# A change to a kernel

A Trainium2 kernel in Tile. Each change is traced through the code before it is run; then its result is given, and at the end why.

## The reference

~~~python
import jax, jax.numpy as jnp
from jax import lax
import numpy as np
D_MODEL = 2048
BATCH = 1
SEQ = 256
DEPTH = 2
CHUNK = 64
N_MIXERS = 2
EPS = 1e-6
GLA_HEADS = 4
GLA_DK = D_MODEL // 2
GLA_DV = D_MODEL
GLA_DK_HEAD = GLA_DK // GLA_HEADS
GLA_DV_HEAD = GLA_DV // GLA_HEADS
GLA_GATE_RANK = 16
GLA_TAU = 16.0
GLA_IN = 2 * GLA_DK + 2 * GLA_DV + GLA_GATE_RANK
SGU_WIDTH = D_MODEL
SGU_BLOCK = 128
SGU_GROUPS = 8
SGU_GROUP_DIM = SGU_WIDTH // SGU_GROUPS
SGU_IN = 3 * SGU_WIDTH
N_GLA_LAYERS = (DEPTH + 1) // 2
N_SGU_LAYERS = DEPTH // 2
kernel_name = "hybrid_gla_sgu_sandwich_trunk"
def rmsnorm(x, gain):
    xf = x.astype(jnp.float32)
    y = xf * lax.rsqrt(jnp.mean(xf * xf, axis=-1, keepdims=True) + EPS)
    return (y * gain.astype(jnp.float32)).astype(x.dtype)
def gla_mixer(h, w_in, w_gate2, b_gate, o_gain, w_out):
    B, S, _ = h.shape
    nc = S // CHUNK
    proj = h @ w_in
    q, k, v, g, glr = jnp.split(
        proj, [GLA_DK, 2 * GLA_DK, 2 * GLA_DK + GLA_DV, 2 * GLA_DK + 2 * GLA_DV], axis=-1)
    log_a = jax.nn.log_sigmoid((glr @ w_gate2 + b_gate).astype(jnp.float32)) / GLA_TAU
    def to_chunks(t, dh):
        return t.astype(jnp.float32).reshape(B, nc, CHUNK, GLA_HEADS, dh).transpose(1, 0, 3, 2, 4)
    qc = to_chunks(q, GLA_DK_HEAD) * (GLA_DK_HEAD ** -0.5)
    kc = to_chunks(k, GLA_DK_HEAD)
    vc = to_chunks(v, GLA_DV_HEAD)
    la = to_chunks(log_a, GLA_DK_HEAD)
    bcum = jnp.cumsum(la, axis=3)
    b_end = bcum[:, :, :, -1:, :]
    k_dec = kc * jnp.exp(b_end - bcum)
    decay = jnp.exp(b_end[:, :, :, 0, :])
    def step(state, xs):
        q_i, k_i, v_i, d_i = xs
        state = state * d_i[..., None] + jnp.einsum('bhck,bhcv->bhkv', k_i, v_i)
        return state, jnp.einsum('bhck,bhkv->bhcv', q_i, state)
    s0 = jnp.zeros((B, GLA_HEADS, GLA_DK_HEAD, GLA_DV_HEAD), jnp.float32)
    _, o = lax.scan(step, s0, (qc, k_dec, vc, decay))
    o = o.transpose(1, 0, 3, 2, 4).reshape(B, S, GLA_HEADS, GLA_DV_HEAD)
    o = o * lax.rsqrt(jnp.mean(o * o, axis=-1, keepdims=True) + EPS)
    o = o.reshape(B, S, GLA_DV) * o_gain.astype(jnp.float32)
    o = o.astype(h.dtype) * jax.nn.silu(g)
    return o @ w_out
def sgu_mixer(h, w_in, ln_gain, ln_bias, w_spatial, b_spatial, w_out):
    B, S, _ = h.shape
    nb = S // SGU_BLOCK
    proj = h @ w_in
    u, v, g = jnp.split(proj, 3, axis=-1)
    u = jax.nn.gelu(u)
    vf = jax.nn.gelu(v).astype(jnp.float32)
    mu = jnp.mean(vf, axis=-1, keepdims=True)
    var = jnp.mean(jnp.square(vf - mu), axis=-1, keepdims=True)
    vn = (vf - mu) * lax.rsqrt(var + EPS) * ln_gain.astype(jnp.float32) + ln_bias.astype(jnp.float32)
    vn = vn.reshape(B, nb, SGU_BLOCK, SGU_GROUPS, SGU_GROUP_DIM)
    pos_chunk = jnp.arange(SGU_BLOCK) // CHUNK
    mask = pos_chunk[:, None] >= pos_chunk[None, :]
    ws = jnp.where(mask[None], w_spatial, 0).astype(jnp.float32)
    vs = jnp.einsum('gij,bnjgd->bnigd', ws, vn) \
        + b_spatial.astype(jnp.float32).T[None, None, :, :, None]
    vs = vs.reshape(B, S, SGU_WIDTH).astype(h.dtype)
    return (u * vs * jax.nn.silu(g)) @ w_out
def setup_inputs(seed: int = 0) -> dict:
    key = jax.random.key(seed)
    ks = jax.random.split(key, 15)
    f32 = jnp.float32
    nrm = lambda k, shape, scale: jax.random.normal(k, shape, f32) * scale
    return {
        "x": nrm(ks[0], (BATCH, SEQ, D_MODEL), 1.0),
        "norm_pre": 1.0 + nrm(ks[1], (DEPTH, D_MODEL), 0.02),
        "norm_post": 1.0 + nrm(ks[2], (DEPTH, D_MODEL), 0.02),
        "gla_w_in": nrm(ks[3], (N_GLA_LAYERS, D_MODEL, GLA_IN), D_MODEL ** -0.5),
        "gla_w_gate2": nrm(ks[4], (N_GLA_LAYERS, GLA_GATE_RANK, GLA_DK), GLA_GATE_RANK ** -0.5),
        "gla_b_gate": nrm(ks[5], (N_GLA_LAYERS, GLA_DK), 0.1),
        "gla_o_gain": 1.0 + nrm(ks[6], (N_GLA_LAYERS, GLA_DV), 0.02),
        "gla_w_out": nrm(ks[7], (N_GLA_LAYERS, GLA_DV, D_MODEL), GLA_DV ** -0.5),
        "sgu_w_in": nrm(ks[8], (N_SGU_LAYERS, D_MODEL, SGU_IN), D_MODEL ** -0.5),
        "sgu_ln_gain": 1.0 + nrm(ks[9], (N_SGU_LAYERS, SGU_WIDTH), 0.02),
        "sgu_ln_bias": nrm(ks[10], (N_SGU_LAYERS, SGU_WIDTH), 0.02),
        "sgu_w_spatial": nrm(ks[11], (N_SGU_LAYERS, SGU_GROUPS, SGU_BLOCK, SGU_BLOCK), SGU_BLOCK ** -0.5),
        "sgu_b_spatial": 1.0 + nrm(ks[12], (N_SGU_LAYERS, SGU_GROUPS, SGU_BLOCK), 0.1),
        "sgu_w_out": nrm(ks[13], (N_SGU_LAYERS, SGU_WIDTH, D_MODEL), SGU_WIDTH ** -0.5),
    }
def reference(x, norm_pre, norm_post, gla_w_in, gla_w_gate2, gla_b_gate, gla_o_gain,
              gla_w_out, sgu_w_in, sgu_ln_gain, sgu_ln_bias, sgu_w_spatial, sgu_b_spatial,
              sgu_w_out):
    for i in range(DEPTH):
        h = rmsnorm(x, norm_pre[i])
        j = i // N_MIXERS
        if i % N_MIXERS == 0:
            y = gla_mixer(h, gla_w_in[j], gla_w_gate2[j], gla_b_gate[j], gla_o_gain[j], gla_w_out[j])
        else:
            y = sgu_mixer(h, sgu_w_in[j], sgu_ln_gain[j], sgu_ln_bias[j], sgu_w_spatial[j],
                          sgu_b_spatial[j], sgu_w_out[j])
        x = x + rmsnorm(y, norm_post[i])
    return x
_drawn_inputs = setup_inputs
def setup_inputs(seed=0):
    import zlib
    import numpy as np
    out = dict(_drawn_inputs(seed))
    spreads = {}
    factors = {}
    for name, (base, spread) in spreads.items():
        noise = np.random.default_rng([zlib.crc32(name.encode()), seed]).standard_normal(out[name].shape)
        drawn = base * np.exp(spread * noise) if base else spread * noise
        out[name] = __import__('jax').numpy.asarray(drawn.astype(out[name].dtype))
    for name, factor in factors.items():
        out[name] = (out[name] * factor).astype(out[name].dtype)
    return out
~~~

## The kernel

This version passes the check below.

~~~python
from contextlib import ExitStack
import concourse.bass as bass
import concourse.tile as tile
from concourse import mybir
from concourse.masks import make_identity
from concourse._compat import with_exitstack
F32 = mybir.dt.float32
F32R = mybir.dt.float32r
BF16 = mybir.dt.bfloat16
AF = mybir.ActivationFunctionType
ALU = mybir.AluOpType
PSUM = bass.MemoryType.PSUM
P = 128
EPS = 1e-6
CHUNK = 64
HEADS = 4
RANK = 16
TAU = 16.0
GROUPS = 8
KC = 2
LAG = 4
AHEAD = 4
WARM = 16
SLOTS = 22
RAWS = 4
SPLITS = 6
@with_exitstack
def trunk(
    ctx: ExitStack,
    tc: tile.TileContext,
    x: bass.AP,
    norm_pre: bass.AP,
    norm_post: bass.AP,
    gla_w_in: bass.AP,
    gla_w_gate2: bass.AP,
    gla_b_gate: bass.AP,
    gla_o_gain: bass.AP,
    gla_w_out: bass.AP,
    sgu_w_in: bass.AP,
    sgu_ln_gain: bass.AP,
    sgu_ln_bias: bass.AP,
    sgu_w_spatial: bass.AP,
    sgu_b_spatial: bass.AP,
    sgu_w_out: bass.AP,
    out: bass.AP,
):
    nc = tc.nc
    D = x.shape[2]
    KT = D // P
    NT = x.shape[1] // P
    DK = D // 2
    NJ = DK // P
    JH = NJ // HEADS
    DV = D // HEADS
    GD = D // GROUPS
    xf = x[0]
    of = out[0]
    C = CHUNK
    S4 = [P, 4, NT * P]
    const = ctx.enter_context(tc.tile_pool(name="const", bufs=1))
    slots = ctx.enter_context(tc.tile_pool(name="slots", bufs=SLOTS))
    wraw = ctx.enter_context(tc.tile_pool(name="wraw", bufs=RAWS))
    wsp = ctx.enter_context(tc.tile_pool(name="wsp", bufs=SPLITS))
    gains = ctx.enter_context(tc.tile_pool(name="gains", bufs=3))
    work = ctx.enter_context(tc.tile_pool(name="work", bufs=5))
    stat = ctx.enter_context(tc.tile_pool(name="stat", bufs=1))
    acc = ctx.enter_context(tc.tile_pool(name="acc", bufs=4, space=PSUM))
    tps = ctx.enter_context(tc.tile_pool(name="tps", bufs=2, space=PSUM))
    aux = ctx.enter_context(tc.tile_pool(name="aux", bufs=2, space=PSUM))
    def small(name, n=1):
        return stat.tile([P, n], F32, name=name, tag=name)
    def slot(shape, dtype, name):
        return slots.tile(shape, dtype, name=name, tag="slot")
    def w512(name, dtype=F32):
        return work.tile([P, 512], dtype, name=name, tag="w512")
    def load(parts, c):
        w = sum(n for _, _, n in parts)
        raw = wraw.tile([P, KC, w], F32, name="raw", tag="raw")
        at = 0
        for src, c0, n in parts:
            nc.sync.dma_start(
                raw[:, :, at : at + n],
                src[c * KC * P : (c + 1) * KC * P, c0 : c0 + n].rearrange("(a p) n -> p a n", p=P),
            )
            at += n
        return raw
    def split(raw):
        shape = [P, KC, raw.shape[2]]
        hi = wsp.tile(shape, F32R, name="whi", tag="whi")
        lo = wsp.tile(shape, F32R, name="wlo", tag="wlo")
        nc.scalar.copy(hi, raw)
        nc.vector.tensor_tensor(lo, raw, hi.bitcast(F32), op=ALU.subtract)
        return hi, lo
    NS = KT // KC
    class Stream:
        def __init__(self, groups, boundaries):
            self.groups = groups
            self.steps = [(g, c) for g in range(len(groups)) for c in range(NS)]
            self.raw, self.split, self.ps, self.live = {}, {}, {}, []
            n = len(self.steps)
            self.order = []
            i = 0
            turns = [b * NS + d for b in boundaries for d in (-LAG, 0) if b * NS + d < n]
            while i < n:
                m = LAG if i in turns else 1
                self.order += [(i + d, t) for t in range(NT) for d in range(m)]
                i += m
        def load(self, i):
            if i < len(self.steps) and i not in self.raw:
                g, c = self.steps[i]
                self.raw[i] = load(self.groups[g]["parts"], c)
        def fetch(self, i):
            if i < len(self.steps) and i not in self.split:
                self.load(i)
                self.split[i] = split(self.raw[i])
        def start(self, gen):
            if gen is not None:
                self.live.append([0, gen])
        def advance(self):
            for e in list(self.live):
                if e[0] > 0:
                    e[0] -= 1
                    continue
                try:
                    e[0] = (next(e[1]) or 1) - 1
                except StopIteration:
                    self.live.remove(e)
        def part(self, i, t):
            g, c = self.steps[i]
            grp = self.groups[g]
            w = sum(n for _, _, n in grp["parts"])
            if c == 0:
                self.ps[g, t] = acc.tile([P, 512], F32, name="acc", tag="acc")
            pt = self.ps[g, t][:, :w]
            ah, al = grp["lhs"]()
            sl = slice(t * P, (t + 1) * P)
            wh, wl = self.split[i]
            for k in range(KC):
                kt = c * KC + k
                xh, xl = ah[kt // 4][:, kt % 4, sl], al[kt // 4][:, kt % 4, sl]
                nc.tensor.matmul(pt, xh, wh[:, k, :], start=kt == 0, stop=False)
                nc.tensor.matmul(pt, xh, wl[:, k, :], start=False, stop=False)
                nc.tensor.matmul(pt, xl, wh[:, k, :], start=False, stop=kt == KT - 1)
            if t == 0 and c == 2 and "pre" in grp:
                self.start(grp["pre"]())
            if c == NS - 1:
                self.start(grp["done"](t, pt))
        def run(self):
            freed, at = 0, 0
            for i, t in self.order:
                self.part(i, t)
                self.advance()
                if t == NT - 1:
                    freed = i + 1
                at = max(at, i)
                for j in range(at + 1, min(at + AHEAD, freed + SPLITS - 1) + 1):
                    self.fetch(j)
            while self.live:
                self.advance()
    def split_T(dst, t, c, tp):
        ah, al = dst
        sl = slice(t * P, (t + 1) * P)
        nc.scalar.copy(ah[c][:, :, sl], tp)
        nc.vector.tensor_tensor(al[c][:, :, sl], tp, ah[c][:, :, sl].bitcast(F32), op=ALU.subtract)
    def transpose4(src):
        tp = tps.tile([P, 4, P], F32, name="tp", tag="tp")
        for k in range(4):
            nc.tensor.transpose(tp[:, k, :], src[:, k * P : (k + 1) * P], ident)
        return tp
    def new_T(name):
        return (
            [slot(S4, F32R, f"{name}h{c}") for c in range(4)],
            [slot(S4, F32R, f"{name}l{c}") for c in range(4)],
        )
    def rstd(sumsq, n, name):
        ms = small(name + "_ms")
        nc.vector.tensor_scalar(ms, sumsq, 1.0 / n, EPS, op0=ALU.mult, op1=ALU.add)
        r = small(name)
        nc.gpsimd.tensor_tensor(r, ms, mhalf, op=ALU.pow)
        return r
    def sumsq(src, dst):
        sq = work.tile([P, 512], BF16, name="sq", tag="sq", bufs=2)
        nc.scalar.activation(sq[:, : src.shape[1]], src, AF.Square, accum_out=dst)
    def row_rstd(src, name):
        ss = small(name + "_ss", 4)
        for c in range(4):
            sumsq(src[:, c * 512 : (c + 1) * 512], ss[:, c : c + 1])
        s1 = small(name + "_s1")
        nc.vector.reduce_sum(s1, ss, axis=mybir.AxisListType.X)
        return rstd(s1, D, name)
    def bcast(vecs, cs):
        g = gains.tile([P, 2, 512], F32, name="gb", tag="gb")
        for i, (v, c) in enumerate(zip(vecs, cs)):
            nc.sync.dma_start(
                g[:, i, :], v[c * 512 : (c + 1) * 512].unsqueeze(0).to_broadcast([P, 512])
            )
        return g
    xs = [const.tile([P, D], F32, name=f"x{t}", tag=f"x{t}") for t in range(NT)]
    vec = const.tile([24, P], F32, name="vec")
    nc.sync.dma_start(vec[0:16], norm_pre[0].rearrange("(a p) -> a p", p=P))
    nc.sync.dma_start(vec[16:24], sgu_b_spatial[0])
    def load_x(c):
        for t in range(NT):
            nc.sync.dma_start(
                xs[t][:, c * 512 : (c + 1) * 512],
                xf[t * P : (t + 1) * P, c * 512 : (c + 1) * 512],
            )
    ident = const.tile([P, P], F32, name="ident")
    make_identity(nc, ident)
    mhalf = const.tile([P, 1], F32, name="mhalf")
    nc.gpsimd.memset(mhalf, -0.5)
    U = const.tile([P, P + 2], F32, name="U")
    nc.gpsimd.memset(U, 0.0)
    for c in range(2):
        r = slice(c * C, (c + 1) * C)
        nc.gpsimd.memset(U[r, r], 1.0 / TAU)
        nc.gpsimd.affine_select(
            out=U[r, r], in_=U[r, r], pattern=[[-1, C]], compare_op=ALU.is_gt,
            fill=0.0, base=0, channel_multiplier=1,
        )
        nc.gpsimd.memset(U[r, P + c : P + c + 1], 1.0 / TAU)
    vecT = const.tile([P, 24], F32, name="vecT")
    gpre0 = vecT[:, 0:16]
    bsp = vecT[:, 16:24]
    hT = new_T("hT")
    def make_hT(c):
        for t in range(NT):
            tp = transpose4(xs[t][:, c * 512 : (c + 1) * 512])
            tmp = w512("ttmp").rearrange("p (a b) -> p a b", b=P)
            nc.vector.tensor_tensor(
                tmp, tp, gpre0[:, c * 4 : c * 4 + 4].unsqueeze(2).to_broadcast([P, 4, P]), op=ALU.mult
            )
            split_T(hT, t, c, tmp)
    W = gla_w_in[0]
    q0, k0, v0, g0, l0 = 0, DK, 2 * DK, 2 * DK + D, 2 * DK + 2 * D
    groups = []
    q, k, la, ek, kd, k2, qT = ([None] * 2 for _ in range(7))
    st = {}
    r0 = [None] * NT
    def q_done(i):
        def f(t, ps):
            if t == 0:
                q[i] = slot([P, NT, 512], F32, f"q{i}")
            if i == 0:
                r0[t] = row_rstd(xs[t], f"r0{t}")
            nc.vector.tensor_scalar(
                q[i][:, t, :], ps, r0[t], float((DK // HEADS) ** -0.5), op0=ALU.mult, op1=ALU.mult
            )
        return f
    for i in range(2):
        groups.append(dict(parts=[(W, q0 + i * 512, 512)], lhs=lambda: hT, done=q_done(i)))
    wg = [None]
    def pre_gate():
        wgr = slot([P, DK], F32, "wgr")
        nc.gpsimd.memset(wgr, 0.0)
        for b in range(4):
            nc.sync.dma_start(wgr[b * 32 : b * 32 + RANK], gla_w_gate2[0])
            nc.sync.dma_start(wgr[b * 32 + RANK : b * 32 + RANK + 1], gla_b_gate)
        wg[0] = slot([P, DK], F32R, "wg")
        yield 8
        nc.scalar.copy(wg[0], wgr)
        for b in (1, 3):
            bs = slice(b * 32, b * 32 + 32)
            nc.vector.tensor_tensor(wg[0][bs], wgr[bs], wg[0][bs].bitcast(F32), op=ALU.subtract)
    groups[1]["pre"] = pre_gate
    G = [const.tile([P, 4, 32], F32, name=f"G{t}", tag=f"G{t}") for t in range(NT)]
    GT = const.tile([P, NT * P], F32R, name="GT")
    for t in range(NT):
        nc.gpsimd.memset(G[t], 0.0)
        nc.gpsimd.memset(G[t][:, 0:2, RANK : RANK + 1], 1.0)
    eS = small("eS", NJ * 4).rearrange("p (j c) -> p j c", c=4)
    dE = small("dE", NJ * 4).rearrange("p (j c) -> p j c", c=4)
    dX = small("dX", NJ * 2).rearrange("p (j c) -> p j c", c=2)
    def gates(t):
        gp = aux.tile([P, 512], F32, name="gp", tag="aux")
        nc.tensor.transpose(gp[:, 0:P], G[t].rearrange("p b n -> p (b n)"), ident)
        nc.vector.tensor_copy(GT[:, t * P : (t + 1) * P], gp[:, 0:P])
        yield 2
        for c in range(2):
            if t == 0:
                la[c] = slot([P, NT, 512], F32, f"la{c}")
                ek[c] = slot(S4, F32, f"ek{c}")
            zp = aux.tile([P, 512], F32, name="zp", tag="aux")
            nc.tensor.matmul(
                zp, GT[:, t * P : (t + 1) * P], wg[0][:, c * 512 : (c + 1) * 512], start=True, stop=True
            )
            za = w512("za")
            nc.scalar.activation(za, zp, AF.Abs)
            nc.scalar.activation(za, za, AF.Exp, scale=-1.0)
            nc.scalar.activation(za, za, AF.Ln, bias=1.0)
            nc.vector.scalar_tensor_tensor(la[c][:, t, :], zp, 0.0, za, op0=ALU.min, op1=ALU.subtract)
        yield 8
        for j0 in range(0, NJ, 2):
            sp = aux.tile([P, 2, P + 2], F32, name="sp", tag="aux")
            for i in range(2):
                j = j0 + i
                nc.tensor.matmul(
                    sp[:, i, :], la[j // 4][:, t, (j % 4) * P : (j % 4 + 1) * P], U, start=True, stop=True
                )
            jl = j0 % 4
            nc.scalar.activation(ek[j0 // 4][:, jl : jl + 2, t * P : (t + 1) * P], sp[:, :, 0:P], AF.Exp)
            nc.vector.tensor_copy(eS[:, j0 : j0 + 2, 2 * t : 2 * t + 2], sp[:, :, P : P + 2])
            yield 1
        nc.scalar.activation(dE[:, :, 2 * t : 2 * t + 2], eS[:, :, 2 * t : 2 * t + 2], AF.Exp)
        if t == 1:
            dS = small("dS", NJ)
            nc.vector.tensor_tensor(dS, eS[:, :, 2], eS[:, :, 3], op=ALU.add)
            nc.vector.tensor_copy(dX[:, :, 0], dE[:, :, 2])
            nc.scalar.activation(dX[:, :, 1], dS, AF.Exp)
    A = [None] * 2
    def keys(t):
        a, b = slice(t * P, t * P + C), slice(t * P + C, (t + 1) * P)
        tt = slice(t * P, (t + 1) * P)
        for c in range(2):
            js = slice(c * 4, c * 4 + 4)
            if t == 0:
                kd[c] = slot(S4, F32, f"kd{c}")
                k2[c] = slot(S4, F32, f"k2{c}")
                qT[c] = slot(S4, F32, f"qT{c}")
                A[c] = [slot([P, 2, 3 * P], F32R, f"A{c}{x}") for x in range(2)]
                for x in range(2):
                    nc.gpsimd.memset(A[c][x].bitcast(F32), 0.0)
            kp = transpose4(k[c][:, t, :])
            nc.vector.tensor_tensor(kd[c][:, :, tt], kp, ek[c][:, :, tt], op=ALU.mult)
            nc.gpsimd.tensor_copy(k2[c][:, :, b], kd[c][:, :, b])
            nc.vector.tensor_tensor(
                k2[c][:, :, a], kd[c][:, :, a],
                dE[:, js, 2 * t + 1 : 2 * t + 2].to_broadcast([P, 4, C]), op=ALU.mult,
            )
            qp = transpose4(q[c][:, t, :])
            nc.scalar.copy(qT[c][:, :, tt], qp)
            yield 1
            if t == 1:
                if c == 0:
                    st["qx"] = slot([P, NJ, P], F32, "qx")
                for e in range(2):
                    es = slice(e * C, (e + 1) * C)
                    nc.vector.tensor_tensor(
                        st["qx"][:, js, es], qT[c][:, :, P + e * C : P + (e + 1) * C],
                        dX[:, js, e : e + 1].to_broadcast([P, 4, C]), op=ALU.mult,
                    )
        if t == 1:
            yield 2
            yield from scores()
    def scores():
        for h in range(HEADS):
            sc = aux.tile([P, 512], F32, name="sc", tag="aux")
            for t in range(NT):
                o = t * P
                for jl in range(JH):
                    j = h * JH + jl
                    c, i = j // 4, j % 4
                    nc.tensor.matmul(
                        sc[0:C, o : o + C], kd[c][:, i, o : o + C], qT[c][:, i, o : o + C],
                        start=jl == 0, stop=jl == JH - 1,
                    )
                for jl in range(JH):
                    j = h * JH + jl
                    c, i = j // 4, j % 4
                    nc.tensor.matmul(
                        sc[:, o + C : o + P], k2[c][:, i, o : o + P], qT[c][:, i, o + C : o + P],
                        start=jl == 0, stop=jl == JH - 1,
                    )
            for jl in range(JH):
                j = h * JH + jl
                nc.tensor.matmul(
                    sc[:, 2 * P : 3 * P], k2[j // 4][:, j % 4, 0:P], st["qx"][:, j, :],
                    start=jl == 0, stop=jl == JH - 1,
                )
            ah, al = (A[h // 2][x][:, h % 2, :] for x in range(2))
            def views(a):
                v = a[:, 0 : 2 * P].rearrange("p (t s) -> p t s", s=P)
                return v[0:C, :, 0:C], v[:, :, C:P], a[:, 2 * P : 3 * P]
            for d, l, s in zip(views(ah), views(al), views(sc)):
                nc.scalar.copy(d, s)
                nc.vector.tensor_tensor(l, s, d.bitcast(F32), op=ALU.subtract)
            yield 1
    kcols = [(0, 336), (336, 344), (680, 344)]
    def k_done(i):
        c0, n = kcols[i]
        def f(t, ps):
            if t == 0 and i == 0:
                k[0] = slot([P, NT, 512], F32, "k0")
            if t == 0 and i == 1:
                k[1] = slot([P, NT, 512], F32, "k1")
            if i == 0:
                gf = small(f"gf{t}", RANK)
                nc.vector.tensor_scalar(gf, ps[:, n:], r0[t], None, op0=ALU.mult)
                ghr = stat.tile([P, RANK], F32R, name=f"ghr{t}", tag=f"ghr{t}")
                nc.vector.tensor_copy(ghr, gf)
                for b in (0, 1):
                    nc.vector.tensor_copy(G[t][:, b, 0:RANK], ghr.bitcast(F32))
                for b in (2, 3):
                    nc.vector.tensor_tensor(G[t][:, b, 0:RANK], gf, ghr.bitcast(F32), op=ALU.subtract)
            for c in range(2):
                a, b = max(c0, c * 512), min(c0 + n, (c + 1) * 512)
                if a < b:
                    nc.vector.tensor_scalar(
                        k[c][:, t, a - c * 512 : b - c * 512], ps[:, a - c0 : b - c0], r0[t], None, op0=ALU.mult
                    )
            yield 3
            if i == 0:
                yield from gates(t)
            if i == 2:
                yield from keys(t)
        return f
    for i, (c0, n) in enumerate(kcols):
        parts = [(W, k0 + c0, n)] + ([(W, l0, RANK)] if i == 0 else [])
        groups.append(dict(parts=parts, lhs=lambda: hT, done=k_done(i)))
    on = [None] * HEADS
    vh, vl = [None] * HEADS, [None] * HEADS
    def v_done(h):
        def f(t, ps):
            if t == 0:
                vh[h] = slot([P, NT, 512], F32R, f"vh{h}")
                vl[h] = slot([P, NT, 512], F32R, f"vl{h}")
                on[h] = slot([P, NT, 512], F32, f"on{h}")
            nc.scalar.activation(vh[h][:, t, :], ps, AF.Copy, scale=r0[t])
            nc.vector.scalar_tensor_tensor(
                vl[h][:, t, :], ps, r0[t], vh[h][:, t, :].bitcast(F32), op0=ALU.mult, op1=ALU.subtract
            )
            yield 4
            op = aux.tile([P, 512], F32, name="op", tag="aux")
            pairs = [(0, 0)] if t == 0 else [(2, 0), (1, 1)]
            ops = []
            for a, s in pairs:
                ah, al = (A[h // 2][x][:, h % 2, a * P : (a + 1) * P] for x in range(2))
                ops += [(ah, vh[h][:, s, :]), (ah, vl[h][:, s, :]), (al, vh[h][:, s, :])]
            for i, (a, b) in enumerate(ops):
                nc.tensor.matmul(op, a, b, start=i == 0, stop=i == len(ops) - 1)
            ss = small(f"oss{h}{t}")
            sumsq(op, ss)
            ro = rstd(ss, DV, f"ro{h}{t}")
            nc.vector.scalar_tensor_tensor(
                on[h][:, t, :], op, ro, st["og"][:, h % 2, :], op0=ALU.mult, op1=ALU.mult
            )
        return f
    def pre_gain(key, vecs, cs):
        def f():
            st[key] = bcast(vecs, cs)
        return f
    for h in range(HEADS):
        grp = dict(parts=[(W, v0 + h * DV, DV)], lhs=lambda: hT, done=v_done(h))
        if h % 2 == 0:
            grp["pre"] = pre_gain("og", [gla_o_gain[0]] * 2, [h, h + 1])
        groups.append(grp)
    def new_T4(key, c, name):
        if key not in st:
            st[key] = ([None] * 4, [None] * 4)
        st[key][0][c] = slot(S4, F32R, f"{name}h{c}")
        st[key][1][c] = slot(S4, F32R, f"{name}l{c}")
    def g_done(h):
        def f(t, ps):
            if t == 0:
                new_T4("ogT", h, "ogT")
            sg = w512("sg")
            nc.scalar.activation(sg, ps, AF.Silu, scale=r0[t])
            nc.vector.tensor_tensor(sg, on[h][:, t, :], sg, op=ALU.mult)
            yield 4
            split_T(st["ogT"], t, h, transpose4(sg))
        return f
    for h in range(HEADS):
        groups.append(dict(parts=[(W, g0 + h * DV, DV)], lhs=lambda: hT, done=g_done(h)))
    def out_groups(key, w_out, gain, name, end):
        yg = [None] * 4
        ss = [small(f"{name}ss{t}", 4) for t in range(NT)]
        def done(c):
            def f(t, ps):
                if t == 0:
                    yg[c] = slot([P, NT, 512], F32, f"{name}g{c}")
                sumsq(ps, ss[t][:, c : c + 1])
                nc.vector.tensor_tensor(yg[c][:, t, :], ps, st[name][:, c % 2, :], op=ALU.mult)
                if c == 3:
                    s1 = small(f"{name}s{t}")
                    nc.vector.reduce_sum(s1, ss[t], axis=mybir.AxisListType.X)
                    yield from end(t, yg, rstd(s1, D, f"{name}r{t}"))
            return f
        gs = [dict(parts=[(w_out, c * 512, 512)], lhs=lambda: st[key], done=done(c)) for c in range(4)]
        for c in (0, 2):
            gs[c]["pre"] = pre_gain(name, [gain] * 2, [c, c + 1])
        return gs
    def add_y(t, c, yg, r):
        cs = slice(c * 512, (c + 1) * 512)
        nc.vector.scalar_tensor_tensor(
            xs[t][:, cs], yg[c][:, t, :], r, xs[t][:, cs], op0=ALU.mult, op1=ALU.add
        )
    r1 = [None] * NT
    def end0(t, yg, r):
        for c in range(4):
            if t == 0:
                new_T4("h2", c, "h2")
            add_y(t, c, yg, r)
            hp = w512("hp")
            eng = nc.vector if c == 0 else nc.gpsimd
            eng.tensor_tensor(
                hp, xs[t][:, c * 512 : (c + 1) * 512], st["gp1", c // 2][:, c % 2, :], op=ALU.mult
            )
            yield 3 if c == 0 else 1
            split_T(st["h2"], t, c, transpose4(hp))
    gs = out_groups("ogT", gla_w_out[0], norm_post[0], "y0", end0)
    def pre_h2():
        for i in range(2):
            st["gp1", i] = bcast([norm_pre[1]] * 2, [2 * i, 2 * i + 1])
    gs[3]["pre"] = pre_h2
    groups += gs
    layer1 = len(groups)
    W2 = sgu_w_in[0]
    vg = [None] * 4
    bst = [small(f"bst{t}", 4 * 6).rearrange("p (c s) -> p c s", s=6) for t in range(NT)]
    wsT = [None] * 2
    def spatial_weights():
        wsr = slot([P, GROUPS, P], F32, "wsr")
        nc.sync.dma_start(wsr, sgu_w_spatial[0].rearrange("g i j -> i g j"))
        for x in range(2):
            wsT[x] = slot([P, GROUPS, P], F32R, f"wsT{x}")
        yield 8
        for c in range(GROUPS // 4):
            gs = slice(c * 4, c * 4 + 4)
            wp = transpose4(wsr[:, gs, :].rearrange("p g j -> p (g j)"))
            nc.scalar.copy(wsT[0][:, gs, :], wp)
            nc.vector.tensor_tensor(wsT[1][:, gs, :], wp, wsT[0][:, gs, :].bitcast(F32), op=ALU.subtract)
            yield 2
        for x in range(2):
            nc.gpsimd.memset(wsT[x][C:P, :, 0:C].bitcast(F32), 0.0)
    def vg_done(c):
        def f(t, ps):
            if t == 0:
                vg[c] = slot([P, NT, 512], F32, f"vg{c}")
            if c == 0:
                r1[t] = row_rstd(xs[t], f"r1{t}")
            nc.scalar.activation(vg[c][:, t, :], ps, AF.Gelu_apprx_tanh, scale=r1[t])
            nc.vector.bn_stats(bst[t][:, c, :], vg[c][:, t, :])
            if c == 3:
                mv = small(f"mv{t}", 2)
                nc.vector.bn_aggr(mv, bst[t].rearrange("p c s -> p (c s)"))
                rv = rstd(mv[:, 1:2], 1.0, f"rv{t}")
                st["ln", t] = mv[:, 0:1], rv
        return f
    for c in range(4):
        groups.append(dict(parts=[(W2, D + c * 512, 512)], lhs=lambda: st["h2"], done=vg_done(c)))
    groups[layer1 + 1]["pre"] = spatial_weights
    u = [None] * 4
    def u_done(c):
        def f(t, ps):
            if t == 0:
                u[c] = slot([P, NT, 512], F32, f"u{c}")
            nc.scalar.activation(u[c][:, t, :], ps, AF.Gelu_apprx_tanh, scale=r1[t])
            a = vg[c][:, t, :]
            mu, rv = st["ln", t]
            nc.vector.tensor_scalar(a, a, mu, rv, op0=ALU.subtract, op1=ALU.mult)
            for i, op in enumerate((ALU.mult, ALU.add)):
                nc.gpsimd.tensor_tensor(a, a, st["lng"][:, i, :], op=op)
        return f
    for c in range(4):
        groups.append(
            dict(
                parts=[(W2, c * 512, 512)], lhs=lambda: st["h2"], done=u_done(c),
                pre=pre_gain("lng", [sgu_ln_gain[0], sgu_ln_bias[0]], [c, c]),
            )
        )
    def sg_done(c):
        def f(t, ps):
            if t == 0:
                new_T4("tT", c, "tT")
            sg = w512("sg2")
            nc.scalar.activation(sg, ps, AF.Silu, scale=r1[t])
            uc = u[c][:, t, :]
            nc.vector.tensor_tensor(uc, uc, sg, op=ALU.mult)
            nh, nl = w512("nh", F32R), w512("nl", F32R)
            nc.scalar.copy(nh, vg[c][:, t, :])
            nc.vector.tensor_tensor(nl, vg[c][:, t, :], nh.bitcast(F32), op=ALU.subtract)
            yield 4
            vp = aux.tile([P, 512], F32, name="vp", tag="aux")
            tt = w512("tt")
            for e in range(2):
                g = 2 * c + e
                es = slice(e * GD, (e + 1) * GD)
                wh, wl = wsT[0][:, g, :], wsT[1][:, g, :]
                nc.tensor.matmul(vp[:, es], wh, nh[:, es], start=True, stop=False)
                nc.tensor.matmul(vp[:, es], wh, nl[:, es], start=False, stop=False)
                nc.tensor.matmul(vp[:, es], wl, nh[:, es], start=False, stop=True)
                nc.vector.scalar_tensor_tensor(
                    tt[:, es], vp[:, es], bsp[:, g : g + 1], uc[:, es], op0=ALU.add, op1=ALU.mult
                )
            yield 3
            split_T(st["tT"], t, c, transpose4(tt))
        return f
    for c in range(4):
        groups.append(dict(parts=[(W2, 2 * D + c * 512, 512)], lhs=lambda: st["h2"], done=sg_done(c)))
    def end1(t, yg, r):
        for c in range(4):
            add_y(t, c, yg, r)
            cs = slice(c * 512, (c + 1) * 512)
            nc.sync.dma_start(of[t * P : (t + 1) * P, cs], xs[t][:, cs])
        return ()
    groups += out_groups("tT", sgu_w_out[0], norm_post[1], "y1", end1)
    s = Stream(groups, [layer1, len(groups)])
    for c in range(4):
        load_x(c)
        s.load(c)
    warm = tps.tile([P, 4, P], F32, name="warm", tag="tp")
    for i in range(WARM):
        nc.tensor.transpose(warm[:, i % 4, :], ident, ident)
    vps = tps.tile([P, 512], F32, name="vps", tag="tp")
    nc.tensor.transpose(vps[:, 0:24], vec, ident[0:24, 0:24])
    nc.vector.tensor_copy(vecT, vps[:, 0:24])
    def hT_rest():
        for c in range(1, 4):
            make_hT(c)
            yield 3
    make_hT(0)
    s.fetch(0)
    s.fetch(1)
    s.start(hT_rest())
    s.run()
_INS = [
    "x", "norm_pre", "norm_post", "gla_w_in", "gla_w_gate2", "gla_b_gate", "gla_o_gain", "gla_w_out",
    "sgu_w_in", "sgu_ln_gain", "sgu_ln_bias", "sgu_w_spatial", "sgu_b_spatial", "sgu_w_out",
]
_OUTS = [((1, 256, 2048), "float32")]
def kernel(**inputs):
    import numpy as _np
    import concourse.bacc as _bacc
    import concourse.tile as _tile
    from concourse import mybir as _mybir
    from concourse.bass_utils import run_bass_kernel_spmd as _run
    nc = _bacc.Bacc("TRN2", target_bir_lowering=False, num_devices=1)
    arrays, args = {}, []
    for name in _INS:
        a = _np.ascontiguousarray(inputs[name])
        arrays[f"in_{name}_dram"] = a
        args.append(nc.dram_tensor(f"in_{name}_dram", a.shape, _mybir.dt.from_np(a.dtype), kind="ExternalInput").ap())
    for i, (shape, dtype) in enumerate(_OUTS):
        dt = _mybir.dt.from_np(_np.dtype(dtype))
        args.append(nc.dram_tensor(f"out_{i}_dram", shape, dt, kind="ExternalOutput").ap())
    with _tile.TileContext(nc) as tc:
        with tc.manual_schedule():
            trunk(tc, *args)
    r = _run(nc, [arrays], core_ids=[0])
    got = tuple(r.results[0][f"out_{i}_dram"] for i in range(len(_OUTS)))
    return got[0]
~~~

## The check

Each version is built for the chip and then run in the instruction-level simulator with its race detector on. The run must end, and the outputs must be finite and agree with the reference within bounds. A version can fail by a data race, a semaphore race, a deadlock, NaN or inf, wrong values, a read of memory that it has not written, or a refusal by the build. The simulator fills memory that was never written with NaN and refuses most reads of bytes that still belong to an earlier tile. Tile gives a tile its slot at its first write; tiles of one tag take their slots in the order in which the code first writes them, while other ready work may be reordered; a deadlock over slots is found when the kernel is built.

## Change 1, to the kernel above

~~~diff
--- before.py
+++ after.py
@@ -21,7 +21,7 @@
 LAG = 4
 AHEAD = 4
 WARM = 16
-SLOTS = 22
+SLOTS = 24
 RAWS = 4
 SPLITS = 6
 @with_exitstack
@@ -139,8 +139,8 @@
                 kt = c * KC + k
                 xh, xl = ah[kt // 4][:, kt % 4, sl], al[kt // 4][:, kt % 4, sl]
                 nc.tensor.matmul(pt, xh, wh[:, k, :], start=kt == 0, stop=False)
-                nc.tensor.matmul(pt, xh, wl[:, k, :], start=False, stop=False)
-                nc.tensor.matmul(pt, xl, wh[:, k, :], start=False, stop=kt == KT - 1)
+                nc.tensor.matmul(pt, xl, wh[:, k, :], start=False, stop=False)
+                nc.tensor.matmul(pt, xh, wl[:, k, :], start=False, stop=kt == KT - 1)
             if t == 0 and c == 2 and "pre" in grp:
                 self.start(grp["pre"]())
             if c == NS - 1:
@@ -271,42 +271,52 @@
     eS = small("eS", NJ * 4).rearrange("p (j c) -> p j c", c=4)
     dE = small("dE", NJ * 4).rearrange("p (j c) -> p j c", c=4)
     dX = small("dX", NJ * 2).rearrange("p (j c) -> p j c", c=2)
-    def gates(t):
-        gp = aux.tile([P, 512], F32, name="gp", tag="aux")
-        nc.tensor.transpose(gp[:, 0:P], G[t].rearrange("p b n -> p (b n)"), ident)
-        nc.vector.tensor_copy(GT[:, t * P : (t + 1) * P], gp[:, 0:P])
-        yield 2
+    def gates():
+        for t in range(NT):
+            gp = aux.tile([P, 512], F32, name="gp", tag="aux")
+            nc.tensor.transpose(gp[:, 0:P], G[t].rearrange("p b n -> p (b n)"), ident)
+            nc.vector.tensor_copy(GT[:, t * P : (t + 1) * P], gp[:, 0:P])
         for c in range(2):
-            if t == 0:
-                la[c] = slot([P, NT, 512], F32, f"la{c}")
-                ek[c] = slot(S4, F32, f"ek{c}")
-            zp = aux.tile([P, 512], F32, name="zp", tag="aux")
-            nc.tensor.matmul(
-                zp, GT[:, t * P : (t + 1) * P], wg[0][:, c * 512 : (c + 1) * 512], start=True, stop=True
-            )
-            za = w512("za")
-            nc.scalar.activation(za, zp, AF.Abs)
-            nc.scalar.activation(za, za, AF.Exp, scale=-1.0)
-            nc.scalar.activation(za, za, AF.Ln, bias=1.0)
-            nc.vector.scalar_tensor_tensor(la[c][:, t, :], zp, 0.0, za, op0=ALU.min, op1=ALU.subtract)
+            la[c] = slot([P, NT, 512], F32, f"la{c}")
+            ek[c] = slot(S4, F32, f"ek{c}")
+        yield 3
+        za = {}
+        for t in range(NT):
+            for c in range(2):
+                zp = aux.tile([P, 512], F32, name="zp", tag="aux")
+                nc.tensor.matmul(
+                    zp, GT[:, t * P : (t + 1) * P], wg[0][:, c * 512 : (c + 1) * 512], start=True, stop=True
+                )
+                za[t, c] = w512("za")
+                nc.scalar.activation(za[t, c], zp, AF.Abs)
+                nc.vector.tensor_scalar(la[c][:, t, :], zp, 0.0, None, op0=ALU.min)
+                yield 1
+        for a in za.values():
+            nc.scalar.activation(a, a, AF.Exp, scale=-1.0)
+        for (t, c), a in za.items():
+            nc.scalar.activation(a, a, AF.Ln, bias=1.0)
+            nc.vector.tensor_tensor(la[c][:, t, :], la[c][:, t, :], a, op=ALU.subtract)
         yield 8
-        for j0 in range(0, NJ, 2):
-            sp = aux.tile([P, 2, P + 2], F32, name="sp", tag="aux")
-            for i in range(2):
-                j = j0 + i
-                nc.tensor.matmul(
-                    sp[:, i, :], la[j // 4][:, t, (j % 4) * P : (j % 4 + 1) * P], U, start=True, stop=True
+        for t in range(NT):
+            for j0 in range(0, NJ, 2):
+                sp = aux.tile([P, 2, P + 2], F32, name="sp", tag="aux")
+                for i in range(2):
+                    j = j0 + i
+                    nc.tensor.matmul(
+                        sp[:, i, :], la[j // 4][:, t, (j % 4) * P : (j % 4 + 1) * P], U,
+                        start=True, stop=True,
+                    )
+                jl = j0 % 4
+                nc.scalar.activation(
+                    ek[j0 // 4][:, jl : jl + 2, t * P : (t + 1) * P], sp[:, :, 0:P], AF.Exp
                 )
-            jl = j0 % 4
-            nc.scalar.activation(ek[j0 // 4][:, jl : jl + 2, t * P : (t + 1) * P], sp[:, :, 0:P], AF.Exp)
-            nc.vector.tensor_copy(eS[:, j0 : j0 + 2, 2 * t : 2 * t + 2], sp[:, :, P : P + 2])
-            yield 1
-        nc.scalar.activation(dE[:, :, 2 * t : 2 * t + 2], eS[:, :, 2 * t : 2 * t + 2], AF.Exp)
-        if t == 1:
-            dS = small("dS", NJ)
-            nc.vector.tensor_tensor(dS, eS[:, :, 2], eS[:, :, 3], op=ALU.add)
-            nc.vector.tensor_copy(dX[:, :, 0], dE[:, :, 2])
-            nc.scalar.activation(dX[:, :, 1], dS, AF.Exp)
+                nc.vector.tensor_copy(eS[:, j0 : j0 + 2, 2 * t : 2 * t + 2], sp[:, :, P : P + 2])
+                yield 1
+        nc.scalar.activation(dE, eS, AF.Exp)
+        dS = small("dS", NJ)
+        nc.vector.tensor_tensor(dS, eS[:, :, 2], eS[:, :, 3], op=ALU.add)
+        nc.vector.tensor_copy(dX[:, :, 0], dE[:, :, 2])
+        nc.scalar.activation(dX[:, :, 1], dS, AF.Exp)
     A = [None] * 2
     def keys(t):
         a, b = slice(t * P, t * P + C), slice(t * P + C, (t + 1) * P)
@@ -327,6 +337,7 @@
                 k2[c][:, :, a], kd[c][:, :, a],
                 dE[:, js, 2 * t + 1 : 2 * t + 2].to_broadcast([P, 4, C]), op=ALU.mult,
             )
+            yield 1
             qp = transpose4(q[c][:, t, :])
             nc.scalar.copy(qT[c][:, :, tt], qp)
             yield 1
@@ -399,8 +410,8 @@
                         k[c][:, t, a - c * 512 : b - c * 512], ps[:, a - c0 : b - c0], r0[t], None, op0=ALU.mult
                     )
             yield 3
-            if i == 0:
-                yield from gates(t)
+            if i == 0 and t == 1:
+                yield from gates()
             if i == 2:
                 yield from keys(t)
         return f
@@ -419,6 +430,7 @@
             nc.vector.scalar_tensor_tensor(
                 vl[h][:, t, :], ps, r0[t], vh[h][:, t, :].bitcast(F32), op0=ALU.mult, op1=ALU.subtract
             )
+            og = st["og"][:, h % 2, :]
             yield 4
             op = aux.tile([P, 512], F32, name="op", tag="aux")
             pairs = [(0, 0)] if t == 0 else [(2, 0), (1, 1)]
@@ -432,7 +444,7 @@
             sumsq(op, ss)
             ro = rstd(ss, DV, f"ro{h}{t}")
             nc.vector.scalar_tensor_tensor(
-                on[h][:, t, :], op, ro, st["og"][:, h % 2, :], op0=ALU.mult, op1=ALU.mult
+                on[h][:, t, :], op, ro, og, op0=ALU.mult, op1=ALU.mult
             )
         return f
     def pre_gain(key, vecs, cs):
@@ -461,7 +473,7 @@
         return f
     for h in range(HEADS):
         groups.append(dict(parts=[(W, g0 + h * DV, DV)], lhs=lambda: hT, done=g_done(h)))
-    def out_groups(key, w_out, gain, name, end):
+    def out_groups(key, w_out, gain, name, end, extra=None):
         yg = [None] * 4
         ss = [small(f"{name}ss{t}", 4) for t in range(NT)]
         def done(c):
@@ -469,6 +481,8 @@
                 if t == 0:
                     yg[c] = slot([P, NT, 512], F32, f"{name}g{c}")
                 sumsq(ps, ss[t][:, c : c + 1])
+                if extra is not None:
+                    extra(t, c, ps)
                 nc.vector.tensor_tensor(yg[c][:, t, :], ps, st[name][:, c % 2, :], op=ALU.mult)
                 if c == 3:
                     s1 = small(f"{name}s{t}")
@@ -485,23 +499,46 @@
             xs[t][:, cs], yg[c][:, t, :], r, xs[t][:, cs], op0=ALU.mult, op1=ALU.add
         )
     r1 = [None] * NT
+    yp, xp = [None] * 4, [None] * 4
+    def extra0(t, c, ps):
+        gp = st["gp", c // 2][:, c % 2, :]
+        if t == 0:
+            yp[c] = slot([P, NT, 512], F32, f"yp{c}")
+            xp[c] = slot([P, NT, 512], F32, f"xp{c}")
+        nc.vector.tensor_tensor(yp[c][:, t, :], ps, st["gq", c // 2][:, c % 2, :], op=ALU.mult)
+        nc.gpsimd.tensor_tensor(xp[c][:, t, :], xs[t][:, c * 512 : (c + 1) * 512], gp, op=ALU.mult)
     def end0(t, yg, r):
+        hp = {}
+        def add(c):
+            if t == 0:
+                new_T4("h2", c, "h2")
+            hp[c] = w512("hp")
+            nc.vector.scalar_tensor_tensor(
+                hp[c], yp[c][:, t, :], r, xp[c][:, t, :], op0=ALU.mult, op1=ALU.add
+            )
+        add(0)
+        add(1)
         for c in range(4):
-            if t == 0:
-                new_T4("h2", c, "h2")
+            yield 3 if c == 0 else 1
+            split_T(st["h2"], t, c, transpose4(hp[c]))
+            if c < 2:
+                add(c + 2)
+        yield 2
+        for c in range(4):
             add_y(t, c, yg, r)
-            hp = w512("hp")
-            eng = nc.vector if c == 0 else nc.gpsimd
-            eng.tensor_tensor(
-                hp, xs[t][:, c * 512 : (c + 1) * 512], st["gp1", c // 2][:, c % 2, :], op=ALU.mult
-            )
-            yield 3 if c == 0 else 1
-            split_T(st["h2"], t, c, transpose4(hp))
-    gs = out_groups("ogT", gla_w_out[0], norm_post[0], "y0", end0)
-    def pre_h2():
-        for i in range(2):
-            st["gp1", i] = bcast([norm_pre[1]] * 2, [2 * i, 2 * i + 1])
-    gs[3]["pre"] = pre_h2
+            yield 1
+        r1[t] = row_rstd(xs[t], f"r1{t}")
+    gs = out_groups("ogT", gla_w_out[0], norm_post[0], "y0", end0, extra0)
+    def pre_y0(i):
+        def f():
+            st["y0"] = bcast([norm_post[0]] * 2, [2 * i, 2 * i + 1])
+            st["gp", i] = bcast([norm_pre[1]] * 2, [2 * i, 2 * i + 1])
+            yield 6
+            st["gq", i] = gains.tile([P, 2, 512], F32, name="gq", tag="gb")
+            nc.gpsimd.tensor_tensor(st["gq", i], st["y0"], st["gp", i], op=ALU.mult)
+        return f
+    for i in range(2):
+        gs[2 * i]["pre"] = pre_y0(i)
     groups += gs
     layer1 = len(groups)
     W2 = sgu_w_in[0]
@@ -526,8 +563,6 @@
         def f(t, ps):
             if t == 0:
                 vg[c] = slot([P, NT, 512], F32, f"vg{c}")
-            if c == 0:
-                r1[t] = row_rstd(xs[t], f"r1{t}")
             nc.scalar.activation(vg[c][:, t, :], ps, AF.Gelu_apprx_tanh, scale=r1[t])
             nc.vector.bn_stats(bst[t][:, c, :], vg[c][:, t, :])
             if c == 3:
@@ -569,7 +604,7 @@
             nh, nl = w512("nh", F32R), w512("nl", F32R)
             nc.scalar.copy(nh, vg[c][:, t, :])
             nc.vector.tensor_tensor(nl, vg[c][:, t, :], nh.bitcast(F32), op=ALU.subtract)
-            yield 4
+            yield 6
             vp = aux.tile([P, 512], F32, name="vp", tag="aux")
             tt = w512("tt")
             for e in range(2):
@@ -579,6 +614,9 @@
                 nc.tensor.matmul(vp[:, es], wh, nh[:, es], start=True, stop=False)
                 nc.tensor.matmul(vp[:, es], wh, nl[:, es], start=False, stop=False)
                 nc.tensor.matmul(vp[:, es], wl, nh[:, es], start=False, stop=True)
+            for e in range(2):
+                g = 2 * c + e
+                es = slice(e * GD, (e + 1) * GD)
                 nc.vector.scalar_tensor_tensor(
                     tt[:, es], vp[:, es], bsp[:, g : g + 1], uc[:, es], op0=ALU.add, op1=ALU.mult
                 )
~~~

### Trace

1. Hunks in order.
- `SLOTS = 24`: tag "slot" grows by two buffers of 4 KiB per partition.
- `part`: the `xl*wh` and `xh*wl` matmuls swap places; `stop` moves to the new last one.
- `gates`: one generator for both t; four `za` tiles (tag w512), two `gp` (tag aux), `la`, `ek`, `eS`, `dE`, `dX`.
- `keys`: an added `yield 1` before the q transpose.
- `k_done`: gates start only at t == 1.
- `v_done`: `og` is captured before the yield.
- `out_groups`: an `extra` hook.
- `extra0`, `end0`, `pre_y0`: new slots `yp`, `xp`; new gains tile `gq`; `r1` moves from `vg_done` to `end0`.
- `sg_done`: `yield 6`; matmuls for both e come before both reads of `vp`.

2. Does SBUF still fit? Bytes per partition, small tiles padded to 32:
- const: 16384 (x) + 512 (vec) + 512 (ident) + 32 + 544 (U) + 96 + 1024 (G) + 1024 (GT) = 20128.
- slots 24*4096 = 98304; wraw 16384; wsp 12*4096 = 49152; gains 12288; w512 10240; sq 2048.
- stat: 352 (eS, dE, dX, dS) + 512 (r0, r1) + 256 (gf, ghr) + 768 (oss, ro) + 512 (y0, y1) + 384 (bst, mv, rv) = 2784.

The sum is 211328. The Trainium skill's SBUF page gives about 208 KiB usable. The margin is about 1,500 bytes: it fits, though narrowly.

3. Matmul order in `part`. At kt = 0, `xh*wh` carries start; `stop=kt == KT - 1` sits on the last of three at kt = 15. The same three products are summed. `al` is read one matmul sooner, but `split_T` writes it in the same call as `ah`. Closed.

4. Gates timing. There are 8 steps of 2 parts, so 16 advances per group. Let a0 be the advance after the last t=1 part of the first k group. `yield 3` puts gates at a3; both `G[t]` were written in the first segments of `k_done`. The two `gp` banks rotate within aux's two. `yield 3` gives a6; `zp` trips run at a6, a7, a8, a9; Exp and Ln at a10; `yield 8` gives a18; eight `sp` trips end at a25; `dE` comes at a26. The third k group ends its t=0 at a31, and keys(0) first reads `ek` at a34. `wg[0]` was set during group 1. `eS` is complete for columns 0..3 before `nc.scalar.activation(dE, eS, AF.Exp)`. Each read has its writer ahead.

5. Can four live `za` exhaust w512 with five buffers? Only `ttmp` came earlier and it is finished; `sg` comes much later. Four of five. The arithmetic is min(z,0) stored in `la`, then minus ln(1+exp(-|z|)), as before. The added `tensor_scalar` has one PSUM input and an SBUF output, legal on VectorE. The `tensor_tensor` that follows is all SBUF.

6. Keys. Let b0 be the advance at the end of the third k group, t=0. keys(0): c0 first half b3, second b4; c1 at b5, b6. keys(1): c0 at b4, b5; `qx` for c0 and c1's first half at b6; second half b7; `qx` for c1 b8; scores b10..b13. `kd[0]` exists at b3 before b4, `kd[1]` at b5 before b6. Slots: hT 8, q 2, k 2, ek 2, five for c0 = 19. At b4 `k0` and `ek0` end, giving 17; c1 takes four at b5 (21), `q0` ends (20), then `qT1` and `qx` (22), while `k1`, `ek1` end. The peak is below 24. v_done reads `A` at b20, after scores.

7. Gains, three buffers of tag gb. `pre_y0(0)` takes `y0`, `gp`, and `gq` six advances later: exactly three. All are last read in the first segments of `done` for c = 0 and 1. `pre_y0(1)` starts in group 15 (c == 2, t == 0), after group 14 ended, so the earlier three are free. Is `gq` written before `extra0` reads it? Six advances are three steps, so it is written at c == 5, and done comes at c == 7. The old `pre_gain` entry on those groups is overwritten, so no fourth tile appears. `og` captured at entry of `v_done` is the tile set by that pair's `pre`.

8. Slots in the first out projection, the most suspicious place. After group 16's t=0: ogT 4 (chunks 2 and 3; chunks 0 and 1 had their last reads in parts (129, 1) and (131, 1)), yg 4, yp 4, xp 4 = 16. h2 needs 8 more, 24 in all. Is there a deadlock? Layer1 is 17, so steps 132..135 run as four t=0 parts, then four t=1 parts. Call the advance after (135, 0) a0. `add(0)`, `add(1)` write only `hp`; `new_T4` claims nothing until `split_T`. At a3 `h2` chunk 0 is written, after part (133, 1) made the last reads of ogT chunk 2: 16. Part (135, 1) precedes advance a4 and issues the last ogT reads, releasing chunk 3's 2. Chunk 1 at a4 makes 16; `add(0)` and `add(1)` for t=1 then end four of yp and xp, so chunks 2 and 3 make 16 again. No cycle: the released reads do not depend on h2.

9. Is h2 written before layer 1 reads it? t=0 chunks at a3, a4, a5, a6; t=1 starts at a4 and writes at a7, a8, a9, a10. Parts (136..139, 0) run at a5..a8 and read chunks 0 and 1; (136..139, 1) at a9..a12; step 140 at a13, a14 first reads chunk 2. All in order. `hp` peaks at four (t=0: 2 and 3; t=1: 0 and 1) of five.

10. `xp` reads xs before its update? `xp[3]` for t=1 is written at a4; `add_y` for t=0 starts at a8 on `xs[0]`, for t=1 at a12. `xp` therefore holds the old x, and `yp*r + xp` equals (x + y*r*gpost)*gpre. `r1[0]` is set at a12, `r1[1]` at a16; `vg_done` first needs them at a19 and a20. GpSimd's operands here are all SBUF, and `yp` has one PSUM input on VectorE.

11. `sg_done`. The second e's `start=True` clears bits of the bank after e=0 is finished but before it is read. The PSUM page says only bits are cleared, not data, so e=0's sums survive. With `yield 6` then 3, the last tT chunk is written at advances 9 and 10 after group 28's t=0 end; step 238 reads it at 14 and 15. w512: nh, nl for two t plus one `sg2` make five; `tt` follows the matmuls that release `nh`, `nl`.

12. Weighing: no fault was found. The riskiest new access is the first write of h2 while yp, xp, yg and ogT hold 14 slots; it closes by the 24 slots. The residual doubt is the SBUF margin of about 1,500 bytes. The forecast is a pass.

Verdict before the run: it passes the check (chance of passing: 88 in 100).

### Result

The version passed the check.

## Why change 1 passed

A near version gave wrong values:

~~~text
output 0 (1, 256, 2048): relative error 2.214e-02 (under 2e-2 is asked for); farthest at (0, 230, 557): 2.4482643604278564 for 2.137935161590576
~~~

From that version to this one:

~~~diff
--- before.py
+++ after.py
@@ -140,6 +140,6 @@
                 xh, xl = ah[kt // 4][:, kt % 4, sl], al[kt // 4][:, kt % 4, sl]
                 nc.tensor.matmul(pt, xh, wh[:, k, :], start=kt == 0, stop=False)
-                nc.tensor.matmul(pt, xh, wl[:, k, :], start=False, stop=False)
-                nc.tensor.matmul(pt, xl, wh[:, k, :], start=False, stop=kt == KT - 1)
+                nc.tensor.matmul(pt, xl, wh[:, k, :], start=False, stop=False)
+                nc.tensor.matmul(pt, xh, wl[:, k, :], start=False, stop=kt == KT - 1)
             if t == 0 and c == 2 and "pre" in grp:
                 self.start(grp["pre"]())
@@ -431,4 +431,5 @@
                 vl[h][:, t, :], ps, r0[t], vh[h][:, t, :].bitcast(F32), op0=ALU.mult, op1=ALU.subtract
             )
+            og = st["og"][:, h % 2, :]
             yield 4
             op = aux.tile([P, 512], F32, name="op", tag="aux")
@@ -444,5 +445,5 @@
             ro = rstd(ss, DV, f"ro{h}{t}")
             nc.vector.scalar_tensor_tensor(
-                on[h][:, t, :], op, ro, st["og"][:, h % 2, :], op0=ALU.mult, op1=ALU.mult
+                on[h][:, t, :], op, ro, og, op0=ALU.mult, op1=ALU.mult
             )
         return f
@@ -523,8 +524,9 @@
             if c < 2:
                 add(c + 2)
-        yield 8
+        yield 2
         for c in range(4):
             add_y(t, c, yg, r)
             yield 1
+        r1[t] = row_rstd(xs[t], f"r1{t}")
     gs = out_groups("ogT", gla_w_out[0], norm_post[0], "y0", end0, extra0)
     def pre_y0(i):
@@ -562,6 +564,4 @@
             if t == 0:
                 vg[c] = slot([P, NT, 512], F32, f"vg{c}")
-            if c == 0:
-                r1[t] = row_rstd(xs[t], f"r1{t}")
             nc.scalar.activation(vg[c][:, t, :], ps, AF.Gelu_apprx_tanh, scale=r1[t])
             nc.vector.bn_stats(bst[t][:, c, :], vg[c][:, t, :])
~~~

The fragile place is the row statistic of layer 1. `add_y` updates `xs[t]` chunk by chunk with a `yield 1` between, while `vg_done`, which has no `yield`, runs outright when `part` calls it, before that part's advance. Tile orders accesses as the code issues them, so a `row_rstd(xs[t], ...)` issued too early reads old x without any race.

Let a0 be the advance after (135, 0). In the near version `yield 8` at a10 puts t=1's `add_y` at a18, a19, a20 and a21. `vg_done(0)` for t=1 is called inside part (143, 1), after a19 and before a20, and there issued `row_rstd(xs[1])`: chunks 2 and 3 were still the old x. `r1[1]` was wrong for rows 128 to 255, and the message's farthest element is in row 230. For t=0 the updates ended at a17, ahead of the read in part (143, 0), which comes between a18 and a19. The message does not name `r1`, but the code's order pins it.

Here `r1[t] = row_rstd(xs[t], f"r1{t}")` follows the `add_y` loop in the same generator, so it cannot be issued before chunk 3. With `yield 2` it comes at a12 and a16, ahead of the uses in the parts just before a19 and a20.

The other differing lines did not cause it: the swapped matmuls sum the same products, and the late `st["og"]` read came one advance before the next pair's `pre`.

On a chip. No chip run of this version is shown, and a pass in the simulator leaves that open.

The trace in hindsight. Step 10 decided it: r1 at a12 and a16 against first uses at a19 and a20 (strictly, in the parts just before those advances, since `vg_done` is a plain function), with `xp` taken from the old x at a4, before the updates at a8 and a12. These recount correctly. The bytes of step 2 (211328, margin about 1,500), the slot counts of steps 6 and 8, and the advances of steps 4, 9 and 11 also recount.

The pass settles the doubt over the SBUF margin, since the build placed everything, and the doubt over slots while `h2` is first written. Step 10 treated the timing as sufficient; the stronger guard is that the statistic now stands after the updates in one generator. No step rested on left-out lines.

To carry over. When in-place updates are delayed across yields in a generator, count the advances to every reader outside it, for each t, and note whether the reader runs in the part or in the advance after it: a read issued too early takes old data with no race, unless it follows the last update in the same generator.
